# HGRN chunk-local scores computed as small diagonal and paired blocks, with a compact accumulator, compact masks and a resized layout pad

A Trainium2 kernel in Tile, reviewed for correctness before it was run.

## The reference

~~~python
import math
import jax
import jax.numpy as jnp
from jax import lax
import numpy as np
D_MODEL = 1024
BATCH = 1
SEQ = 256
DEPTH = 1
DEC_BATCH = 1
DEC_SEQ = 2048
PAST_LEN = 512
GRID_W = 64
MIX_W = D_MODEL
GROUP_W = MIX_W // 4
N_IN_BLOCKS = 10
D_FF = 4 * D_MODEL
EPS = 1e-6
F_MIN = 1e-30
ADA_CHUNKS = 6
CONV_K = 31
CONV_PAD = CONV_K // 2
GM_CHUNK = 128
GM_HEADS = 4
GM_HD = GROUP_W // GM_HEADS
HG_HEADS = 4
HG_DK = GROUP_W // HG_HEADS
HG_CHUNK = 64
S5_IN = 16
S5_GROUPS = GROUP_W // S5_IN
S5_P = 64
POS_BASE = 10000.0
kernel_name = 'hybrid_diffusion_ctx_prefix_step'
def rms_norm(x, g):
    xf = x.astype(jnp.float32)
    y = xf * lax.rsqrt(jnp.mean(jnp.square(xf), axis=-1, keepdims=True) + EPS)
    return (y * g.astype(jnp.float32)).astype(x.dtype)
def layer_norm(x, g, b):
    xf = x.astype(jnp.float32)
    mu = jnp.mean(xf, axis=-1, keepdims=True)
    var = jnp.mean(jnp.square(xf - mu), axis=-1, keepdims=True)
    y = (xf - mu) * lax.rsqrt(var + EPS)
    return (y * g.astype(jnp.float32) + b.astype(jnp.float32)).astype(x.dtype)
def grid_pos_embed(n_tokens, dtype):
    rows = n_tokens // GRID_W
    r, col = jnp.meshgrid(jnp.arange(rows, dtype=jnp.float32), jnp.arange(GRID_W, dtype=jnp.float32), indexing='ij')
    r = r.reshape(-1)
    col = col.reshape(-1)
    quarter = D_MODEL // 4
    freq = jnp.exp(-math.log(POS_BASE) * jnp.arange(quarter, dtype=jnp.float32) / quarter)
    ar = r[:, None] * freq
    ac = col[:, None] * freq
    return jnp.concatenate([jnp.sin(ar), jnp.cos(ar), jnp.sin(ac), jnp.cos(ac)], axis=-1).astype(dtype)
def conformer_conv(a_val, a_gate, w, b, ln_g, ln_b):
    u = a_val * jax.nn.sigmoid(a_gate)
    u = lax.conv_general_dilated(u, w[:, None, :].astype(u.dtype), window_strides=(1,),
                                 padding=[(CONV_PAD, CONV_PAD)], dimension_numbers=('NWC', 'WIO', 'NWC'),
                                 feature_group_count=GROUP_W)
    return jax.nn.silu(layer_norm(u + b, ln_g, ln_b))
def chunk_gmlp(u, v, g, ws, bs):
    bsz, t, _ = u.shape
    n = t // GM_CHUNK
    vh = rms_norm(v, g).reshape(bsz, n, GM_CHUNK, GM_HEADS, GM_HD)
    sv = jnp.einsum('hts,bnshd->bnthd', ws, vh) + jnp.transpose(bs)[None, None, :, :, None]
    return u * sv.reshape(bsz, t, GROUP_W)
def hgrn_scan(q, k, v, log_f, s0):
    bsz, t, h, _ = q.shape
    n = t // HG_CHUNK
    def chunks(a):
        return jnp.moveaxis(a.reshape(bsz, n, HG_CHUNK, h, a.shape[-1]), 1, 0)
    lower = jnp.tril(jnp.ones((HG_CHUNK, HG_CHUNK), dtype=bool))[None, :, :, None, None]
    def step(S, inp):
        qc, kc, vc, lf = inp
        b = jnp.cumsum(lf, axis=1)
        b_end = b[:, -1]
        inter = jnp.einsum('blhk,bhkv->blhv', qc * jnp.exp(b), S)
        diff = jnp.minimum(b[:, :, None] - b[:, None, :], 0.0)
        decay = jnp.where(lower, jnp.exp(diff), 0.0)
        scores = jnp.einsum('bthk,bshk,btshk->bhts', qc, kc, decay)
        intra = jnp.einsum('bhts,bshv->bthv', scores, vc)
        S = jnp.exp(b_end)[..., None] * S + jnp.einsum('bshk,bshv->bhkv', kc * jnp.exp(b_end[:, None] - b), vc)
        return S, inter + intra
    s_end, o = lax.scan(step, s0, (chunks(q), chunks(k), chunks(v), chunks(log_f)))
    return jnp.moveaxis(o, 0, 1).reshape(bsz, t, h, v.shape[-1]), s_end
def hgrn_mixer(zq, zi, zg, zf_fwd, zf_bwd, lb_fwd, lb_bwd, norm_g, s0):
    bsz, t, _ = zq.shape
    def heads(a):
        return a.astype(jnp.float32).reshape(bsz, t, HG_HEADS, HG_DK)
    q = jax.nn.silu(heads(zq))
    v = heads(zi)
    def forget(zf, lb):
        lb = lb.astype(jnp.float32).reshape(HG_HEADS, HG_DK)
        f = lb + (1.0 - lb) * jax.nn.sigmoid(heads(zf))
        return jnp.log(jnp.maximum(f, F_MIN)), 1.0 - f
    lf_f, k_f = forget(zf_fwd, lb_fwd)
    lf_b, k_b = forget(zf_bwd, lb_bwd)
    s0 = s0.astype(jnp.float32)
    o_f, s_f = hgrn_scan(q, k_f, v, lf_f, s0[:, 0])
    o_b, s_b = hgrn_scan(jnp.flip(q, 1), jnp.flip(k_b, 1), jnp.flip(v, 1), jnp.flip(lf_b, 1), s0[:, 1])
    o = o_f + jnp.flip(o_b, 1)
    o = rms_norm(o, norm_g.reshape(HG_HEADS, HG_DK)).reshape(bsz, t, GROUP_W)
    out = o * jax.nn.silu(zg.astype(jnp.float32))
    return out.astype(zq.dtype), jnp.stack([s_f, s_b], axis=1)
def s5_scan(u, a_re, a_im, log_dt, b_re, b_im, c_re, c_im, s0_re, s0_im):
    A = lax.complex(a_re, a_im)
    dt = jnp.exp(log_dt)[:, None]
    a_bar = jnp.exp(A * dt)
    b_bar = ((a_bar - 1.0) / A)[..., None] * lax.complex(b_re, b_im)
    bu = jnp.einsum('gpc,btgc->btgp', b_bar, u.astype(jnp.complex64))
    a_seq = jnp.broadcast_to(a_bar, bu.shape)
    def compose(earlier, later):
        return later[0] * earlier[0], later[0] * earlier[1] + later[1]
    a_cum, h = lax.associative_scan(compose, (a_seq, bu), axis=1)
    h = h + a_cum * lax.complex(s0_re, s0_im)[:, None]
    y = jnp.einsum('gcp,btgp->btgc', lax.complex(c_re, c_im), h).real
    return y, h[:, -1]
def s5_mixer(zu, a_re, a_im, log_dt, b_re, b_im, c_re, c_im, d, glu_w, glu_b, s0_re, s0_im):
    bsz, t, _ = zu.shape
    f32 = lambda a: a.astype(jnp.float32)
    u = f32(zu).reshape(bsz, t, S5_GROUPS, S5_IN)
    def run(i, uu):
        return s5_scan(uu, f32(a_re[i]), f32(a_im[i]), f32(log_dt[i]), f32(b_re[i]), f32(b_im[i]),
                       f32(c_re[i]), f32(c_im[i]), f32(s0_re[:, i]), f32(s0_im[:, i]))
    y_f, h_f = run(0, u)
    y_b, h_b = run(1, jnp.flip(u, 1))
    y = (y_f + jnp.flip(y_b, 1)).reshape(bsz, t, GROUP_W) + f32(d) * f32(zu)
    y = jax.nn.gelu(y)
    out = y * jax.nn.sigmoid(jnp.dot(y, f32(glu_w)) + f32(glu_b))
    h_end = jnp.stack([h_f, h_b], axis=1)
    return out.astype(zu.dtype), jnp.real(h_end), jnp.imag(h_end)
def token_mixing(h, hg_s0, s5_s0_re, s5_s0_im, P, l):
    z = jnp.dot(h, P['w_in'][l])
    a_val, a_gate, g_u, g_v, h_q, h_i, h_g, h_ff, h_fb, s5_u = jnp.split(z, N_IN_BLOCKS, axis=-1)
    o_conv = conformer_conv(a_val, a_gate, P['conv_w'][l], P['conv_b'][l], P['conv_ln_g'][l], P['conv_ln_b'][l])
    o_gm = chunk_gmlp(g_u, g_v, P['gmlp_norm_g'][l], P['gmlp_ws'][l], P['gmlp_bs'][l])
    o_hg, hg_end = hgrn_mixer(h_q, h_i, h_g, h_ff, h_fb, P['hgrn_lb'][0, l], P['hgrn_lb'][1, l],
                              P['hgrn_norm_g'][l], hg_s0)
    o_s5, s5_re, s5_im = s5_mixer(s5_u, P['s5_a_re'][l], P['s5_a_im'][l], P['s5_log_dt'][l], P['s5_b_re'][l],
                                  P['s5_b_im'][l], P['s5_c_re'][l], P['s5_c_im'][l], P['s5_d'][l],
                                  P['s5_glu_w'][l], P['s5_glu_b'][l], s5_s0_re, s5_s0_im)
    mixed = jnp.concatenate([o_conv, o_gm, o_hg, o_s5], axis=-1)
    return jnp.dot(mixed, P['w_out'][l]), hg_end, s5_re, s5_im
def trunk_layer(x, cond, hg_s0, s5_s0_re, s5_s0_im, P, l):
    ada = jnp.dot(jax.nn.silu(cond), P['ada_w'][l]) + P['ada_b'][l]
    sh1, sc1, g1, sh2, sc2, g2 = jnp.split(ada[:, None, :], ADA_CHUNKS, axis=-1)
    h = rms_norm(x, P['norm1_g'][l]) * (1.0 + sc1) + sh1
    mix, hg_end, s5_re, s5_im = token_mixing(h, hg_s0, s5_s0_re, s5_s0_im, P, l)
    x = x + g1 * mix
    h = rms_norm(x, P['norm2_g'][l]) * (1.0 + sc2) + sh2
    x = x + g2 * jnp.dot(jnp.square(jax.nn.relu(jnp.dot(h, P['mlp_w1'][l]))), P['mlp_w2'][l])
    return x, hg_end, s5_re, s5_im
def setup_inputs(seed: int = 0) -> dict:
    key = jax.random.key(seed)
    keys = list(jax.random.split(key, 48))
    def nrm(shape, scale):
        return scale * jax.random.normal(keys.pop(), shape, jnp.float32)
    def gain(shape):
        return 1.0 + nrm(shape, 0.02)
    L = DEPTH
    inputs = {}
    inputs['x_prompt'] = nrm((BATCH, SEQ, D_MODEL), 1.0)
    inputs['x_sample'] = nrm((DEC_BATCH, DEC_SEQ, D_MODEL), 1.0)
    inputs['state_hgrn'] = nrm((DEC_BATCH, L, 2, HG_HEADS, HG_DK, HG_DK), 0.5)
    inputs['state_s5_re'] = nrm((DEC_BATCH, L, 2, S5_GROUPS, S5_P), 0.3)
    inputs['state_s5_im'] = nrm((DEC_BATCH, L, 2, S5_GROUPS, S5_P), 0.3)
    inputs['c'] = nrm((DEC_BATCH, D_MODEL), 1.0)
    inputs['c_ctx'] = nrm((D_MODEL,), 1.0)
    inputs['norm1_g'] = gain((L, D_MODEL))
    inputs['norm2_g'] = gain((L, D_MODEL))
    inputs['ada_w'] = nrm((L, D_MODEL, ADA_CHUNKS * D_MODEL), 0.5 * D_MODEL ** -0.5)
    inputs['ada_b'] = nrm((L, ADA_CHUNKS * D_MODEL), 0.02)
    inputs['w_in'] = nrm((L, D_MODEL, N_IN_BLOCKS * GROUP_W), D_MODEL ** -0.5)
    inputs['conv_w'] = nrm((L, CONV_K, GROUP_W), CONV_K ** -0.5)
    inputs['conv_b'] = nrm((L, GROUP_W), 0.02)
    inputs['conv_ln_g'] = gain((L, GROUP_W))
    inputs['conv_ln_b'] = nrm((L, GROUP_W), 0.02)
    inputs['gmlp_norm_g'] = gain((L, GROUP_W))
    inputs['gmlp_ws'] = nrm((L, GM_HEADS, GM_CHUNK, GM_CHUNK), GM_CHUNK ** -0.5)
    inputs['gmlp_bs'] = nrm((L, GM_HEADS, GM_CHUNK), 0.02)
    inputs['hgrn_lb_logits'] = nrm((2, L, GROUP_W), 0.1)
    inputs['hgrn_norm_g'] = gain((L, GROUP_W))
    inputs['s5_a_re'] = -0.5 + nrm((L, 2, S5_GROUPS, S5_P), 0.01)
    inputs['s5_a_im'] = math.pi * jnp.arange(S5_P, dtype=jnp.float32) + nrm((L, 2, S5_GROUPS, S5_P), 0.01)
    inputs['s5_log_dt'] = jax.random.uniform(keys.pop(), (L, 2, S5_GROUPS), jnp.float32,
                                             math.log(1e-3), math.log(1e-1))
    inputs['s5_b_re'] = nrm((L, 2, S5_GROUPS, S5_P, S5_IN), (2 * S5_IN) ** -0.5)
    inputs['s5_b_im'] = nrm((L, 2, S5_GROUPS, S5_P, S5_IN), (2 * S5_IN) ** -0.5)
    inputs['s5_c_re'] = nrm((L, 2, S5_GROUPS, S5_IN, S5_P), (2 * S5_P) ** -0.5)
    inputs['s5_c_im'] = nrm((L, 2, S5_GROUPS, S5_IN, S5_P), (2 * S5_P) ** -0.5)
    inputs['s5_d'] = nrm((L, GROUP_W), 0.5)
    inputs['s5_glu_w'] = nrm((L, GROUP_W, GROUP_W), GROUP_W ** -0.5)
    inputs['s5_glu_b'] = nrm((L, GROUP_W), 0.02)
    inputs['w_out'] = nrm((L, MIX_W, D_MODEL), MIX_W ** -0.5)
    inputs['mlp_w1'] = nrm((L, D_MODEL, D_FF), D_MODEL ** -0.5)
    inputs['mlp_w2'] = nrm((L, D_FF, D_MODEL), D_FF ** -0.5)
    inputs['final_norm_g'] = gain((D_MODEL,))
    return inputs
def reference(x_prompt, x_sample, state_hgrn, state_s5_re, state_s5_im, c, c_ctx,
              norm1_g, norm2_g, ada_w, ada_b, w_in, conv_w, conv_b, conv_ln_g, conv_ln_b,
              gmlp_norm_g, gmlp_ws, gmlp_bs, hgrn_lb_logits, hgrn_norm_g,
              s5_a_re, s5_a_im, s5_log_dt, s5_b_re, s5_b_im, s5_c_re, s5_c_im, s5_d, s5_glu_w, s5_glu_b,
              w_out, mlp_w1, mlp_w2, final_norm_g):
    lb_soft = jax.nn.softmax(hgrn_lb_logits.astype(jnp.float32), axis=1)
    hgrn_lb = jnp.cumsum(lb_soft, axis=1) - lb_soft[:, :1]
    P = {'norm1_g': norm1_g, 'norm2_g': norm2_g, 'ada_w': ada_w, 'ada_b': ada_b, 'w_in': w_in,
         'conv_w': conv_w, 'conv_b': conv_b, 'conv_ln_g': conv_ln_g, 'conv_ln_b': conv_ln_b,
         'gmlp_norm_g': gmlp_norm_g, 'gmlp_ws': gmlp_ws, 'gmlp_bs': gmlp_bs,
         'hgrn_lb': hgrn_lb, 'hgrn_norm_g': hgrn_norm_g,
         's5_a_re': s5_a_re, 's5_a_im': s5_a_im, 's5_log_dt': s5_log_dt, 's5_b_re': s5_b_re,
         's5_b_im': s5_b_im, 's5_c_re': s5_c_re, 's5_c_im': s5_c_im, 's5_d': s5_d,
         's5_glu_w': s5_glu_w, 's5_glu_b': s5_glu_b, 'w_out': w_out, 'mlp_w1': mlp_w1, 'mlp_w2': mlp_w2}
    xp = x_prompt
    bp = xp.shape[0]
    hg_zero = jnp.zeros((bp, 2, HG_HEADS, HG_DK, HG_DK), jnp.float32)
    s5_zero = jnp.zeros((bp, 2, S5_GROUPS, S5_P), jnp.float32)
    cond_ctx = c_ctx[None, :]
    hg_states, s5_re_states, s5_im_states = [], [], []
    for l in range(DEPTH):
        xp, hg_end, s5_re, s5_im = trunk_layer(xp, cond_ctx, hg_zero, s5_zero, s5_zero, P, l)
        hg_states.append(hg_end)
        s5_re_states.append(s5_re)
        s5_im_states.append(s5_im)
    y_prompt = rms_norm(xp, final_norm_g)
    new_state_hgrn = jnp.stack(hg_states, axis=1).astype(x_prompt.dtype)
    new_state_s5_re = jnp.stack(s5_re_states, axis=1).astype(x_prompt.dtype)
    new_state_s5_im = jnp.stack(s5_im_states, axis=1).astype(x_prompt.dtype)
    xs = x_sample + grid_pos_embed(x_sample.shape[1], x_sample.dtype)[None]
    for l in range(DEPTH):
        xs, _, _, _ = trunk_layer(xs, c, state_hgrn[:, l], state_s5_re[:, l], state_s5_im[:, l], P, l)
    y_sample = rms_norm(xs, final_norm_g)
    return (y_prompt, y_sample, new_state_hgrn, new_state_s5_re, new_state_s5_im)
_first_inputs = setup_inputs
def setup_inputs(seed=0):
    import zlib
    import numpy as np
    out = dict(_first_inputs(seed))
    spreads = {}
    factors = {'state_hgrn': 8.0,
     'state_s5_re': 8.0,
     'state_s5_im': 8.0,
     'norm2_g': 6.465,
     'conv_b': 8.0,
     'conv_ln_g': 8.0,
     'conv_ln_b': 8.0,
     'gmlp_norm_g': 8.0,
     'gmlp_bs': 8.0,
     'hgrn_norm_g': 8.0,
     's5_a_re': 4.432,
     's5_c_re': 8.0,
     's5_c_im': 8.0,
     's5_glu_w': 8.0,
     's5_glu_b': 8.0,
     'final_norm_g': 2.735}
    for name, (base, spread) in spreads.items():
        noise = np.random.default_rng([zlib.crc32(name.encode()), seed]).standard_normal(out[name].shape)
        drawn = base * np.exp(spread * noise) if base else spread * noise
        out[name] = jnp.asarray(drawn.astype(out[name].dtype))
    for name, factor in factors.items():
        out[name] = (out[name] * factor).astype(out[name].dtype)
    return out
_narrow_inputs = setup_inputs
def setup_inputs(seed=0):
    out = dict(_narrow_inputs(seed))
    wider = {'state_hgrn': 9.47,
     'conv_ln_g': 6.9,
     'conv_ln_b': 6.36,
     'gmlp_norm_g': 3.96,
     'gmlp_bs': 4.25,
     'hgrn_norm_g': 7.1,
     's5_a_re': 4.43,
     's5_glu_b': 12.0}
    for name, times in wider.items():
        mean = out[name].mean()
        out[name] = (mean + times * (out[name] - mean)).astype(out[name].dtype)
    return out
_drawn_inputs = setup_inputs
def setup_inputs(seed=0):
    import zlib
    import numpy as np
    out = dict(_drawn_inputs(seed))
    spreads = {}
    factors = {'s5_glu_b': 4.16}
    for name, (base, spread) in spreads.items():
        noise = np.random.default_rng([zlib.crc32(name.encode()), seed]).standard_normal(out[name].shape)
        drawn = base * np.exp(spread * noise) if base else spread * noise
        out[name] = jnp.asarray(drawn.astype(out[name].dtype))
    for name, factor in factors.items():
        out[name] = (out[name] * factor).astype(out[name].dtype)
    return out
~~~

## The kernel before

This version passed the check below.

Parts that the change does not touch are left out, as marked.

~~~python
import math
from contextlib import ExitStack
import numpy as np
import concourse.bass as bass
import concourse.tile as tile
from concourse import mybir
from concourse._compat import with_exitstack
F32 = mybir.dt.float32
F32R = mybir.dt.float32r
I32 = mybir.dt.int32
AF = mybir.ActivationFunctionType
ALU = mybir.AluOpType
AX = mybir.AxisListType
PSUM = bass.MemoryType.PSUM
DRAM = bass.MemoryType.DRAM
D_MODEL = 1024
GW = 256
GRID_W = 64
EPS = 1e-6
F_MIN = 1e-30
CONV_K = 31
PAD = 15
HEADS = 4
DK = 64
S5G = 16
S5L = 8
CTX = 256
LAT = 2048
TOK = CTX + LAT
JC = CTX // S5L
JL = LAT // S5L
J = JC + JL
CH = 128
NCH = TOK // CH
TWO_PI = 2.0 * math.pi
BLOCKS = [(0, 256, 0)] + [(256 + 512 * i, 512, 1) for i in range(4)]
DEFER = (1, 3)
AHEAD = 2
X0 = 3132
ROT = ((0, 1, 2, 3), (0, 1))
# ... lines 41 to 57 left out
def trunk_kernel(ctx, tc, I, O):
    nc = tc.nc
    V, A, G, PE, SP = nc.vector, nc.scalar, nc.gpsimd, nc.tensor, nc.sync
    dram = ctx.enter_context(tc.tile_pool(name="dram", bufs=1, space=DRAM))
    cst = ctx.enter_context(tc.tile_pool(name="cst", bufs=1))
    wts = ctx.enter_context(tc.tile_pool(name="wts", bufs=1))
    act = ctx.enter_context(tc.tile_pool(name="act", bufs=1))
# ... lines 65 to 69 left out
    def pg():
        return psums["g"].tile([128, 512], F32, tag="pg", name=nm("pg"))
    def pa():
        return psums["a"].tile([128, 512], F32, tag="pa", name=nm("pa"))
    def pb():
        return psums["b"].tile([128, 512], F32, tag="pb", name=nm("pb"))
    def pdd():
        return psums["d"].tile([128, 512], F32, tag="pd", name=nm("pd"))
    def psc():
        return psums["s"].tile([128, 1024], F32, tag="ps", name=nm("psc"))
    def f32(ap):
        return ap.bitcast(F32)
    def const(name, shape, src, dt=F32, pool=None, q=None):
        t = (pool or cst).tile(shape, dt, tag=name, name=name)
        (q or SP).dma_start(t, src)
        return t
    s5p = cst.tile([128, 3, 16], F32, tag="s5p", name="s5p")
# ... lines 87 to 93 left out
    ones = cst.tile([128, 128], F32, tag="ones", name="ones")
    V.memset(ones, 1.0)
    hones = cst.tile([128, 128], F32, tag="hones", name="hones")
# ... lines 97 to 99 left out
    hind = cst.tile([128, 2], F32, tag="hind", name="hind")
    V.tensor_copy(hind, hones[:, 0:128:64])
    epsb = cst.tile([128, 1], F32, tag="epsb", name="epsb")
    V.memset(epsb, EPS)
    lb = cst.tile([128, 4], F32, tag="lb", name="lb")
    omlb = cst.tile([128, 4], F32, tag="omlb", name="omlb")
    lbt = cst.tile([128, 4], F32, tag="lbt", name="lbt")
# ... lines 107 to 114 left out
    def wtile():
        return wts.tile([128, 2, 1024], F32R, tag="whl", name=nm("whl"), bufs=4)
# ... lines 117 to 127 left out
    def load_unit(src, pool_only=True, every=3):
        raw = wts.tile([128, 1024], F32, tag="wraw", name=nm("wraw"), bufs=3)
# ... lines 130 to 132 left out
    def kept_unit(name, i, pool_only=True, every=3, keep=True):
# ... lines 134 to 137 left out
        raw = wts.tile([128, 1024], F32, tag="wraw", name=nm("wraw"), bufs=3)
# ... lines 139 to 152 left out
    csil = cst.tile([128, 8, 2], F32, tag="csil", name="csil")
    A.activation(csil, cond, AF.Sigmoid)
    V.tensor_tensor(csil, csil, cond, ALU.mult)
    adaT = cst.tile([128, 48, 2], F32, tag="adaT", name="adaT")
    gs1 = cst.tile([128, 2, 8], F32, tag="gs1", name="gs1")
    gs2 = cst.tile([128, 2, 8], F32, tag="gs2", name="gs2")
    def dt_(name, shape, dt=F32):
        return dram.tile(shape, dt, tag=name, name=name)
    NB = len(BLOCKS)
# ... lines 162 to 172 left out
    def xblock(pool, b, bufs=1, w=None, halves=1, engs=None, pos=False):
        t0, n, _ = BLOCKS[b]
        x8 = pool.tile([128, 8, w or n], F32, tag="x8", name=nm("x8"), bufs=bufs)
# ... lines 176 to 192 left out
    def rms_rstd(pool, x8, n, eng=None, ps=None, cols=False):
        acc = None
        for k in range(8):
            sq = pool.tile([128, x8.shape[2]], F32, tag="sq", name=nm("sq"), bufs=2)
# ... lines 197 to 210 left out
    def rstd_rows(n, scale, ps, heads=1, in_place=False, sums=None):
        m = n // 128
        r = act.tile([128, 8], F32, tag="rcol", name=nm("rcol"), bufs=2)[:, :m * heads]
# ... lines 214 to 222 left out
        rstd = act.tile([128, 512], F32, tag="rstd", name=nm("rstd"), bufs=2)
# ... lines 224 to 228 left out
    def rstd_of(ps, n, scale, in_place=False):
        A.activation(ps[:, :n], ps[:, :n], AF.Sqrt, bias=epsb, scale=scale)
        rstd = ps if in_place else act.tile([128, 512], F32, tag="rstd", name=nm("rstd"), bufs=2)
        V.reciprocal(rstd[:, :n], ps[:, :n])
        return rstd
    def hl(pool, w=512):
        hi = pool.tile([128, w], F32R, tag="hi", name=nm("hi"))
        lo = pool.tile([128, w], F32R, tag="lo", name=nm("lo"))
        return hi, lo
    def modulate1(pool, hpool, x8, n, rstd, gain, shift, k, w=512, t=None):
        if t is None:
            t = pool.tile([128, w], F32, tag="hm", name=nm("hm"), bufs=2)
# ... lines 241 to 247 left out
    rt8 = cst.tile([128, 16], F32, tag="rt8", name="rt8")
# ... lines 249 to 261 left out
    def s5_small(sp):
        def sm(tag, shape=(128, 16)):
            return sp.tile(list(shape), F32, tag=tag, name=nm(tag))
# ... lines 265 to 288 left out
        MAGIC = 12582912.0
# ... lines 290 to 292 left out
        def reduce_angle(r, th, kk):
# ... lines 294 to 297 left out
            V.scalar_tensor_tensor(r, kk, -C3, r, ALU.mult, ALU.add)
            V.tensor_scalar(r, r, 3.1415925, -3.1415925, ALU.min, ALU.max)
        def sincos(si, co, cm1, r):
            A.activation(si, r, AF.Sin)
# ... lines 302 to 341 left out
        V.memset(pc[1][:, :, 0:1], 0.0)
        for t_, off, one in ((pb, 0, (u8r.unsqueeze(2), u8i.unsqueeze(2))),
                             (pc, 1, (pb[0][:, :, 15:16], pb[1][:, :, 15:16]))):
            for i in range(2):
                V.tensor_copy(t_[i][:, :, off:off + 1], one[i])
            m = 1
            while m < (16 if off == 0 else 15):
                m2 = min(m, 15 - m) if off else m
                tmp = sm("tP", (128, 16, 16))[:, :, :m2]
                cmul(V, [x[:, :, off + m:off + m + m2] for x in t_], [x[:, :, off:off + m2] for x in t_],
                     [x[:, :, off + m - 1:off + m].to_broadcast([128, 16, m2]) for x in t_], tmp)
                m *= 2
        SP.dma_start(smD, pk)
        return cfr, cfi, pw, pb, pc
    def s5_tables(sp, scr, small):
        def sm(tag, shape=(128, 16)):
            return sp.tile(list(shape), F32, tag=tag, name=nm(tag))
# ... lines 359 to 364 left out
        k0 = sm("k0", (128, 16, 16))[64:80]
        V.tensor_tensor(k0, ident[64:80, 64:80].unsqueeze(1).to_broadcast([16, 16, 16]),
                        sd.unsqueeze(2).to_broadcast([16, 16, 16]), ALU.mult)
        bzs = [sm(f"bz{i}", (128, 2, 4, 96)) for i in range(2)]
        for bz in bzs:
            G.memset(bz, 0.0)
        pwd = sm("pwd", (128, 3, 2, 4, 2, 4))
        for i, m in enumerate((1, 2, 4)):
            for ri in range(2):
                A.activation(pwd[:, i, ri], pw[m][ri].rearrange("p (q g) -> p q g", g=4).unsqueeze(2)
                             .to_broadcast([128, 4, 2, 4]), AF.Copy)
        ph = sm("wtr", (128, 4, 2, 128))
        ph = ph.rearrange("p g r m -> p (g r m)")
        pv = [ph[:, 512 * i:512 * i + 512].rearrange("p (g j) -> p g j", j=JC) for i in range(2)]
        for i in range(2):
            A.activation(pv[i][:, :, 0:16], pb[i], AF.Copy)
        cmul(G, [x[:, :, 16:32] for x in pv], pb, [x[:, :, 1:2].to_broadcast([128, 16, 16]) for x in pc],
             sm("tC", (128, 16, 16)))
        SP.dma_start(phcD, ph)
        def cm(o, a, br, bi, g_, n):
            t = [sm(x, (128, 512))[:, :2 * g_ * n].rearrange("p (r g n) -> p r g n", r=2, n=n) for x in ("tA", "tB")]
            for t_, b_ in zip(t, (br, bi)):
                V.tensor_tensor(t_, a, b_.unsqueeze(1).unsqueeze(3).to_broadcast([128, 2, g_, n]), ALU.mult)
            V.tensor_tensor(o[:, 0], t[0][:, 0], t[1][:, 1], ALU.subtract)
            V.tensor_tensor(o[:, 1], t[0][:, 1], t[1][:, 0], ALU.add)
        for q in range(4):
            gs = slice(4 * q, 4 * q + 4)
            t = scr[:, q % 2].rearrange("p (r g n) -> p r g n", r=2, g=8)
            cm(t[:, :, 0:4, 0:16], bc2[:, 0, :, gs, :], cfr[:, gs], cfi[:, gs], 4, 16)
# ... lines 394 to 403 left out
            for ri in range(2):
# ... lines 405 to 407 left out
                ps = psums["t" if q < 2 else "u"].tile([128, 512], F32, tag="pt", name=nm("pt"))
# ... lines 409 to 413 left out
            for ri in range(2):
                sc = 1.0 if ri == 0 else -1.0
                A.activation(cp[0:64, :, ri, :].rearrange("p g (t c) -> p g t c", t=8), ev[ri][0:64, :, 1:9, :],
                             AF.Copy, scale=sc)
                A.activation(cp[64:128, :, ri, :].rearrange("p g (t c) -> p g t c", t=8),
                             ev[ri][64:128, :, 8:0:-1, :], AF.Copy, scale=sc)
            SP.dma_start(tabD[gs, :, 384:640].rearrange("g p f -> p g f"), cp.rearrange("p g r m -> p g (r m)"))
            bz = bzs[q % 2]
            for lo_, hi_, o_ in ((0, 64, 0), (64, 128, 32), (0, 128, 64)):
                for ri in range(2):
                    V.tensor_scalar(bz[lo_:hi_, ri, :, o_:o_ + 16], t[lo_:hi_, ri, 0:4, 0:16],
                                    -1.0 if ri else 1.0, None, ALU.mult)
            ks = sm("ks", (64, 4, 8, 16))
            ps = psums["t" if q < 2 else "u"].tile([128, 512], F32, tag="pt", name=nm("pt"))
# ... lines 428 to 442 left out
    def ada_late(ap_):
        c32 = cond32(ap_)
        for q in range(16):
            aws = []
            for r in range(2):
                aw = ap_.tile([128, 4, 256], F32, tag="awt", name=nm("awt"), bufs=2)
                SP.dma_start(aw, I["ada_w1"][q, :, 4 * r:4 * r + 4, :])
                aws.append(aw)
            ada_unit(pb(), aws, c32, ap_, slice(16 + 2 * q, 18 + 2 * q))
            if q == 11:
                for c in range(2):
                    V.scalar_tensor_tensor(gs2[:, c, :], adaT[:, 32:40, c], 1.0, n2g, ALU.add, ALU.mult)
            yield
    tot = cst.tile([128, 4, NCH], F32, tag="tot", name="tot")
# ... lines 457 to 476 left out
    def t_out(b, i, ps, vt, p1):
        A.activation(vt[:, i, :], ps[:, 0:256], AF.Copy)
        st = p1.tile([128, 256], F32, tag="st", name=nm("st"), bufs=2)
# ... lines 480 to 483 left out
    def vt_tile(p1):
        return p1.tile([128, 4, 256], F32, tag="vt", name=nm("vt"), bufs=2)
    def q_out(b, ps, p1):
        n = BLOCKS[b][1]
        qn = p1.tile([128, 512], F32, tag="qn", name=nm("qn"))
# ... lines 489 to 491 left out
    def f_tile(p1):
        return p1.tile([128, 1024], F32, tag="f", name=nm("f"), bufs=2)
    def f_out(b, h, ps, f):
# ... lines 495 to 497 left out
        A.activation(v, v, AF.Identity, bias=lb[:, h:h + 1], scale=omlb[:, h:h + 1])
    def pass1_t(b, hs, p1):
        us = [kept_unit("w_p1t", i) for i in range(4)]
        vt = vt_tile(p1)
        for i in range(BLOCKS[b][1] // CH):
            ps = pg()
            for k in range(8):
                wh, wl = (x[:, (k % 2) * 512:(k % 2) * 512 + 512] for x in us[k // 2])
                gemm_tm(ps, 512, [x[:, i * 128:(i + 1) * 128] for x in hs[k]], wh, wl, k == 0, k == 7)
            t_out(b, i, ps, vt, p1)
        return vt
    def pass1_g(b, pair, hs, p1):
        n = BLOCKS[b][1]
        ps = pg()
        gemm_cm(ps, n, kept_unit("w_p1c", 3 * pair), hs)
        qn = q_out(b, ps, p1)
        f = f_tile(p1)
        for hh in range(2):
            ps = pg()
# ... lines 517 to 519 left out
    def cond32(rpool):
        c32 = rpool.tile([128, 8, 32], F32, tag="c32", name=nm("c32"))
# ... lines 522 to 524 left out
    def ada_unit(pt, aws, c32, rpool, blocks):
# ... lines 526 to 529 left out
        row = rpool.tile([128, 256], F32, tag="row", name=nm("row"))
        A.activation(row, pt[:, 0:256], AF.Copy)
        for j in range(2):
            PE.matmul(pt[:, 256 + 2 * j:258 + 2 * j], row[:, j * 128:(j + 1) * 128], sel, start=True, stop=True)
        V.tensor_tensor(adaT[:, blocks, :], pt[:, 256:260].rearrange("p (j c) -> p j c", j=2),
                        adab[:, blocks].unsqueeze(2).to_broadcast([128, 2, 2]), ALU.add)
    def first_block(b, adap, xp, hp, p1):
        t0, n, c = BLOCKS[b]
        m = n // CH
        w = 512 + 2 * 128
        def load(k):
            aw = adap.tile([128, 8, 256], F32, tag="aw", name=nm("aw"), bufs=2)
            SP.dma_start(aw, I["ada_w0"][k])
            raw = wts.tile([128, 1024], F32, tag="wraw", name=nm("wraw"), bufs=3)
# ... lines 544 to 547 left out
        c32 = cond32(adap)
        x8 = xblock(xp, b, w=512, halves=4, engs=(V, G, V), pos=True)
        loads = [load(k) for k in range(4)]
        yield
        ps = pg()
        for k in range(0, 8, 2):
            sq = [xp.tile([128, 512], F32, tag=tag, name=nm("sq"), bufs=2) for tag in ("sq", "hm")]
# ... lines 555 to 562 left out
        def ready(k):
            aw, raw = loads[k]
            ada_unit(pa(), (aw[:, 0:4], aw[:, 4:8]), c32, adap, slice(k, k + 9, 8))
            V.scalar_tensor_tensor(gs1[:, :, k], adaT[:, 8 + k, :], 1.0, n1g[:, k:k + 1].to_broadcast([128, 2]),
                                   ALU.add, ALU.mult)
            hs.append(modulate1(xp, hp, x8, n, rstd, gs1[:, c, :], adaT[:, 0:8, c], k))
            ws_.append(split_unit(raw, True, w))
        ready(0)
        for k in range(8):
# ... lines 572 to 574 left out
            if k == 0:
                pts = [psums["w"].tile([128, 512], F32, tag="pw", name=nm("pw")) for _ in range(m - 1)] + [pg()]
# ... lines 577 to 580 left out
            for i in range(2):
                ws = slice(512 + 128 * i, 640 + 128 * i)
                PE.matmul(pcs[i][:, :n], hi[:, ws], hs[k][0][:, :n], start=k == 0, stop=False)
                PE.matmul(pcs[i][:, :n], hi[:, ws], hs[k][1][:, :n], start=False, stop=False)
                PE.matmul(pcs[i][:, :n], lo[:, ws], hs[k][0][:, :n], start=False, stop=k == 7)
            if k + 4 < 8:
                loads.append(load(k + 4))
        state0.append((b, pts, pcs, hs, p1))
    state0 = []
    def first_out():
        b, pts, pcs, hs, p1 = state0[0]
        m, n = len(pts), BLOCKS[b][1]
        pass1_save(b, hs)
        vt = vt_tile(p1)
        qn = q_out(b, pcs[0], p1)
        f = f_tile(p1)
        f_out(b, 0, pcs[1], f)
        for i in (m - 1,) + tuple(range(m - 1)):
            t_out(b, i, pts[i], vt, p1)
        ps = pg()
        gemm_cm(ps, n, kept_unit("w_p1c", 2), hs)
# ... lines 602 to 604 left out
    def hgrn_local(b, pair, qn, f, vt, p1, qz, Sx, masks_):
        t0, n, c = BLOCKS[b]
        n2 = 2 * n
        m = n // CH
        m2 = 2 * m
        c0 = t0 // CH
        def w(tag):
            return p1.tile([128, 1024], F32, tag=tag, name=nm(tag), bufs=2)
        kt, q, at = w("kt"), w("q"), w("at")
        f = f[:, :n2]
        for hh in range(2):
            for d in range(2):
                SP.dma_start(q[64 * d:64 * d + 64, hh * n:(hh + 1) * n], qn[hh * 64:hh * 64 + 64, :n])
        G.tensor_scalar(kt[:, :n2], f, -1.0, 1.0, ALU.mult, ALU.add)
        V.tensor_scalar(f, f, F_MIN, None, ALU.max)
        sc = psc()
        for i in range(m2):
            s_ = slice(i * 128, i * 128 + 128)
            PE.matmul(sc[:, s_], kt[:, s_], q[:, s_], start=True, stop=True)
        V.tensor_tensor(q[:, :n2], q[:, :n2], f, ALU.mult)
        A.activation(at[:, :n2], sc[:, :n2], AF.Copy)
        yield
        tcur = f
        tnx = p1.tile([128, 768], F32, tag="tnx", name=nm("tnx"), bufs=2)
        a3 = at[:, :n2].rearrange("p (m t) -> p m t", t=128)
        for lv in range(7):
            cs = 1 << lv
            mm = n2 // (2 * cs)
            def v4(t, lo_, hi_, half):
                return t[lo_:hi_, :n2].rearrange("p (m two c) -> p m two c", two=2, c=cs)[:, :, half, :]
            tv = tcur.rearrange("p (m two) -> p m two", two=2)
            def tb(lo_, hi_, half):
                return tv[lo_:hi_, :, half:half + 1].to_broadcast([64, mm, cs])
            if lv < len(qz):
                z = qz[lv]
            else:
                z = p1.tile([128, 1024], F32, tag="qzr", name=nm("qzr"), bufs=2)
                G.memset(v4(z, 0, 64, 0), 0.0)
                G.memset(v4(z, 64, 128, 1), 0.0)
            A.activation(v4(z, 0, 64, 1), v4(q, 0, 64, 1), AF.Copy)
            A.activation(v4(z, 64, 128, 0), v4(q, 64, 128, 0), AF.Copy)
            sc = psc()
            hm = mm // 2
            for hh in range(2):
                for i in range(hh * m, hh * m + m):
                    s_ = slice(i * 128, i * 128 + 128)
                    PE.matmul(sc[:, s_], kt[:, s_], z[:, s_], start=True, stop=True)
                hs_ = slice(hh * hm, hh * hm + hm)
                for eng, lo_, hi_, half in ((V, 0, 64, 0), (G, 64, 128, 1)):
                    kv = v4(kt, lo_, hi_, half)[:, hs_, :]
                    eng.tensor_tensor(kv, kv, tb(lo_, hi_, 1 - half)[:, hs_, :], ALU.mult)
            V.tensor_tensor(v4(q, 0, 64, 1), v4(q, 0, 64, 1), tb(0, 64, 0), ALU.mult)
            V.tensor_tensor(v4(q, 64, 128, 0), v4(q, 64, 128, 0), tb(64, 128, 1), ALU.mult)
            if lv == 6:
                V.tensor_tensor(tot[:, 2 * pair:2 * pair + 2, c0:c0 + m],
                                tv[:, :, 0].rearrange("p (h m) -> p h m", h=2),
                                tv[:, :, 1].rearrange("p (h m) -> p h m", h=2), ALU.mult)
            else:
                nxt = tnx[:, 512 * (lv % 2):512 * (lv % 2) + mm]
                V.tensor_tensor(nxt, tv[:, :, 0], tv[:, :, 1], ALU.mult)
                tcur = nxt
            s3 = sc[:, :n2].rearrange("p (m t) -> p m t", t=128)
            if lv >= 5:
                for o_ in range(0, 128, cs):
                    x_ = o_ ^ cs
                    A.activation(a3[o_:o_ + cs, :, x_:x_ + cs], s3[o_:o_ + cs, :, x_:x_ + cs], AF.Copy)
            else:
                V.copy_predicated(a3, masks_[:, lv, :].unsqueeze(1).to_broadcast([128, m2, 128]), s3)
            yield
        SP.dma_start(qD[b][:, 2 * pair:2 * pair + 2, :], q[:, :n2].rearrange("p (h t) -> p h t", h=2))
        pt = psc()
        for i in range(m2):
            PE.transpose(pt[:, i * 128:i * 128 + 128], kt[:, i * 128:i * 128 + 128], ident)
        A.activation(kt[:, :n2], pt[:, :n2], AF.Copy)
        po = psc()
        for i in range(m):
            for hh in range(2):
                h = 2 * pair + hh
                PE.matmul(po[hh * 64:hh * 64 + 64, i * 128:i * 128 + 128], vt[:, i, h * 64:h * 64 + 64],
                          at[:, hh * n + i * 128:hh * n + i * 128 + 128], start=True, stop=True)
        ol = at
        A.activation(ol[:, :n], po[:, :n], AF.Copy)
        SP.dma_start(oD[b][:, pair, :], ol[:, :n])
        for hh in range(2):
            h = 2 * pair + hh
            for i in range(m):
                o_ = 512 + (hh * m + i) * 64
                PE.matmul(po[:, o_:o_ + 64], kt[:, hh * n + i * 128:hh * n + i * 128 + 128],
                          vt[:, i, h * 64:h * 64 + 64], start=True, stop=True)
        pd = po[:, 512:512 + m2 * 64].rearrange("p (h m v) -> p h m v", h=2, v=64)
        St, i0 = (Sx[0], 0) if b == 0 else (Sx[1], c0 - CTX // CH)
        A.activation(St[0:64, 2 * pair:2 * pair + 2, i0 + 2:i0 + 2 + m, :], pd[0:64], AF.Copy)
# ... lines 697 to 719 left out
    def s5_io(sp):
        s0 = sp.tile([128, 2, 16], F32, tag="s0", name="s0")
# ... lines 722 to 724 left out
    def s5_ctx(sp, phc, rtc):
        def w(tag):
            return sp.tile([128, 16, JC], F32, tag=tag, name=nm(tag))
        u = w("u")
        pu = pdd()
        for q in range(4):
            zc = sp.tile([JC, 8, 64], F32, tag="zc", name=nm("zc"), bufs=2)
            SP.dma_start(zc, s5uD[0][:, 64 * q:64 * q + 64].rearrange("(j s) c -> j s c", s=8))
            uc = sp.tile([JC, 4, 128], F32, tag="uc", name=nm("uc"))
# ... lines 734 to 740 left out
        for q in range(4):
            ta = sp.tile([128, 4, 256], F32, tag="ta", name=nm("ta"), bufs=2)
            SP.dma_start(ta, tabD[4 * q:4 * q + 4, :, 128:384].rearrange("g p f -> p g f"))
            for gq in range(4):
                g = 4 * q + gq
                for ri in range(2):
                    PE.matmul(pds[ri][:, g * JC:(g + 1) * JC], ta[:, gq, 128 * ri:128 * ri + 128], u[:, g, :],
                              start=True, stop=True)
        d = [w("dr"), w("di")]
        for ri in range(2):
# ... lines 751 to 769 left out
        so = sp.tile([128, 2, 16], F32, tag="so", name="so")
        e = JC - 1
        for ri, (x, y_, op) in enumerate(((m[0], m[1], ALU.subtract), (m[2], m[3], ALU.add))):
            o = hh[ri]
            V.tensor_tensor(so[:, ri, :].unsqueeze(2), x[:, :, e:JC], y_[:, :, e:JC], op)
            V.memset(o[0:64, :, 0:1], 0.0)
            V.memset(o[64:128, :, e:JC], 0.0)
# ... lines 777 to 782 left out
        for q in range(4):
            tb = sp.tile([128, 4, 384], F32, tag="tb", name=nm("tb"), bufs=2)
# ... lines 785 to 790 left out
        for qh in range(2):
            yc = sp.tile([128, 4, 256], F32, tag="ta", name=nm("yc"), bufs=2)
# ... lines 793 to 800 left out
    def s5_lat(sp, s0):
        pk = sp.tile([128, 72 * 16], F32, tag="pk", name="pk2")
        SP.dma_start(pk, smD)
        _, _, _, pb, pc = s5_pack(pk)
        for q in range(4):
            cs = slice(64 * q, 64 * q + 64)
            zl = sp.tile([128, 2, 8, 64], F32, tag="zl", name=nm("zl"))
            for a in range(2):
                SP.dma_start(zl[:, a], s5uD[1][1024 * a:1024 * a + 1024, cs].rearrange("(j s) c -> j s c", s=8))
            ul = sp.tile([128, 2, 4, 128], F32, tag="ul", name=nm("ul"))
            for a in range(2):
                A.activation(ul[:, a].rearrange("j g (s c) -> j s g c", s=8),
                             zl[:, a].rearrange("j s (g c) -> j s g c", g=4), AF.Copy)
            yl = sp.tile([128, 2, 8, 64], F32, tag="yl", name=nm("yl"))
            for gq in range(4):
                g = 4 * q + gq
                def w(tag, bufs=2):
                    return sp.tile([128, JL], F32, tag=tag, name=nm(tag), bufs=bufs)
                tab = sp.tile([128, 640], F32, tag="tab", name=nm("tab"), bufs=2)
                SP.dma_start(tab, tabD[g])
                ph = sp.tile([128, 2, JL], F32, tag="ph", name=nm("ph"), bufs=2)
                v = [ph[:, ri, :].rearrange("p (a b) -> p a b", a=16) for ri in range(2)]
                cmul(G, v, [x[:, g, :].unsqueeze(1).to_broadcast([128, 16, 16]) for x in pb],
                     [x[:, g, :].unsqueeze(2).to_broadcast([128, 16, 16]) for x in pc],
                     sp.tile([128, 16, 16], F32, tag="tC", name=nm("tC")))
                ps = pdd()
# ... lines 827 to 831 left out
                for ri in range(2):
                    PE.matmul(ps[:, JL * ri:JL * ri + JL], tab[:, 128 + 128 * ri:256 + 128 * ri], u,
                              start=True, stop=True)
                d2 = sp.tile([128, 2, JL], F32, tag="d", name=nm("d"), bufs=2)
                pv = ps.rearrange("p (r j) -> p r j", r=2)
# ... lines 837 to 847 left out
                gg = sp.tile([128, 2, JL], F32, tag="d", name=nm("gg"), bufs=2)
                for ri in range(2):
                    V.tensor_tensor_scan(gg[:, ri, :], rt8[:, g:g + 1].to_broadcast([128, JL]), m[2 * ri],
                                         s0[:, ri, g:g + 1], ALU.mult, ALU.add)
                m = rot(gg, ROT[1])
                hh = sp.tile([128, 2, JL], F32, tag="hh", name=nm("hh"), bufs=2)
# ... lines 854 to 860 left out
                for a in range(2):
                    as_ = slice(128 * a, 128 * a + 128)
                    PE.matmul(ps[:, as_], u[:, as_], tab[:, 0:128], start=True, stop=False)
                    PE.matmul(ps[:, as_], hh[:, 0, as_], tab[:, 384:512], start=False, stop=False)
                    PE.matmul(ps[:, as_], hh[:, 1, as_], tab[:, 512:640], start=False, stop=True)
                A.activation(yl[:, :, :, 16 * gq:16 * gq + 16],
                             ps[:, :JL].rearrange("j (a s c) -> j a s c", a=2, s=8), AF.Copy)
                yield
            for a in range(2):
                SP.dma_start(s5yD[1][1024 * a:1024 * a + 1024, cs].rearrange("(j s) c -> j s c", s=8), yl[:, a])
    def s5_out(b, sp):
        t0, n, _ = BLOCKS[b]
        yt = sp.tile([128, n // 128, 256], F32, tag="ytk", name=nm("ytk"))
# ... lines 874 to 876 left out
        for hf in range(2):
# ... lines 878 to 880 left out
            y = sp.tile([128, n], F32, tag=f"yo{hf}", name=nm("yo"))
            A.activation(y[:, :n], ps[:, :n], AF.Copy)
            t = sp.tile([128, n], F32, tag="gt", name=nm("gt"))
# ... lines 884 to 890 left out
        for hf in range(2):
# ... lines 892 to 894 left out
            sg = sp.tile([128, n], F32, tag="gt", name=nm("sgd"))
# ... lines 896 to 898 left out
    def pass2(b, p2, hp, hs, Sx, gates, gmg, gmw, gmb):
# ... lines 900 to 909 left out
        def w(tag, bufs=1):
            return p2.tile([128, 512], F32, tag=tag, name=nm(tag), bufs=bufs)
# ... lines 912 to 923 left out
        vraw = p2.tile([128, 4, 256], F32, tag="vraw", name=nm("vraw"), bufs=1)
        sr = p2.tile([128, 16], F32, tag="sr", name=nm("sr"))
# ... lines 926 to 942 left out
        for pair in range(2):
# ... lines 944 to 948 left out
            for i in range(m):
                for hh in range(2):
                    h = 2 * pair + hh
                    PE.matmul(psv[hh * 64:hh * 64 + 64, i * 128:i * 128 + 128],
                              vraw[:, i, h * 64:h * 64 + 64], gmw[:, h, :], start=True, stop=True)
            sv = w("uv", 2)
            V.tensor_tensor(sv[:, :n].rearrange("p (m t) -> p m t", t=128),
                            psv[:, :n].rearrange("p (m t) -> p m t", t=128),
                            gmb[:, pair, :].unsqueeze(1).to_broadcast([128, m, 128]), ALU.add)
            V.tensor_tensor(sv[:, :n], sv[:, :n], ug[:, :n], ALU.mult)
            SP.dma_start(mixD[b][:, 2 + pair, :], sv[:, :n])
# ... lines 960 to 968 left out
    def hgrn_out(b, pair, p2, sg, Sx):
# ... lines 970 to 972 left out
        def w(tag, bufs=1):
            return p2.tile([128, 512], F32, tag=tag, name=nm(tag), bufs=bufs)
# ... lines 975 to 980 left out
        for i in range(m):
            for hh in range(2):
                PE.matmul(po[hh * 64:hh * 64 + 64, i * 128:i * 128 + 128], St[:, 2 * pair + hh, i0 + i + 1, :],
                          qe[hh][:, i * 128:i * 128 + 128], start=True, stop=True)
        V.tensor_tensor(ol[:, :n], po[:, :n], ol[:, :n], ALU.add)
        sq = w("ws", 2)
        A.activation(sq[:, :n], ol[:, :n], AF.Square)
        pn = pa()
        PE.matmul(pn[:, :n], hones, sq[:, :n], start=True, stop=True)
        rstd = rstd_of(pn, n, 1.0 / DK, True)
        V.scalar_tensor_tensor(ol[:, :n], ol[:, :n], hgg[:, pair:pair + 1], rstd[:, :n], ALU.mult, ALU.mult)
        G.tensor_tensor(ol[:, :n], ol[:, :n], sg[:, :n], ALU.mult)
        SP.dma_start(mixD[b][:, 4 + pair, :], ol[:, :n])
    def conv(b, p2):
        t0, n, c = BLOCKS[b]
        u2 = p2.tile([128, 2, n + 2 * PAD], F32, tag="u2", name=nm("u2"), bufs=1)
# ... lines 997 to 1005 left out
        def w(tag, bufs=1):
            return p2.tile([128, n], F32, tag=tag, name=nm(tag), bufs=bufs)
# ... lines 1008 to 1016 left out
        ps = pb()
        PE.matmul(ps[:, :n], ones, s[:, :n], start=True, stop=True)
        sq = [w("ct", 2), w("ct", 2)]
        for i in range(2):
# ... lines 1021 to 1023 left out
        ps = pb()
        PE.matmul(ps[:, :n], ones, sq[0][:, :n], start=True, stop=True)
        rstd = rstd_of(ps, n, 1.0 / GW, True)
        for i in range(2):
            V.tensor_tensor(acc[i][:, :n], acc[i][:, :n], rstd[:, :n], ALU.mult)
# ... lines 1029 to 1033 left out
    def tmp(p3, n):
        return p3.tile([128, n], F32, tag="t", name=nm("t"), bufs=4)
# ... lines 1036 to 1071 left out
    def mlp_down(b, quart, fs, x8, tick, os=range(8), ts=None):
        t0, n, c = BLOCKS[b]
        ts = ts or slice(0, n)
        n = ts.stop - ts.start
        for o in os:
# ... lines 1077 to 1081 left out
    def final(b, x8, p3, ts=None):
        t0 = BLOCKS[b][0]
        ts = ts or slice(0, BLOCKS[b][1])
        n = ts.stop - ts.start
        xs = x8[:, :, ts]
# ... lines 1087 to 1093 left out
    posr = cst.tile([128, 4, 32], F32, tag="posr", name="posr")
    posc = cst.tile([128, 4, 64], F32, tag="posc", name="posc")
    n2g = cst.tile([128, 8], F32, tag="n2g", name="n2g")
    fng = cst.tile([128, 8], F32, tag="fng", name="fng")
    cvw = cst.tile([128, 2, 31], F32, tag="cvw", name="cvw")
    cvb = cst.tile([128, 2], F32, tag="cvb", name="cvb")
    lng = cst.tile([128, 2], F32, tag="lng", name="lng")
    lnb = cst.tile([128, 2], F32, tag="lnb", name="lnb")
    hgg = cst.tile([128, 2], F32, tag="hgg", name="hgg")
    glub = cst.tile([128, 2], F32, tag="glub", name="glub")
# ... lines 1104 to 1113 left out
    def pool(stack, name, bufs=1, side="left"):
        return stack.enter_context(tc.tile_pool(name=name, bufs=bufs, side=side))
    def psum(stack, **banks):
        for key, n in banks.items():
            psums[key] = stack.enter_context(tc.tile_pool(name=nm("ps" + key), bufs=n, space=PSUM))
# ... lines 1119 to 1125 left out
    edge = pool(ctx, "edge", side="right").tile([128, 8], F32, tag="edge", name="edge")
# ... lines 1127 to 1129 left out
    scr = spool.tile([128, 2, 2304], F32, tag="Sl", name="scr")
    hp = None
    with ExitStack() as e1:
# ... lines 1133 to 1156 left out
        Sx = [spool.tile([128, 4, 4, 64], F32, tag="Sc", name="Sc"),
              spool.tile([128, 4, LAT // CH + 2, 64], F32, tag="Sl", name="Sl")]
# ... lines 1159 to 1166 left out
                    state[1] = pass1_t(b, state[0], p1a)
                g_ = pass1_g(b, pair, state[0], p1a)
            vt = state[1]
            if pair == 1 and i // 2 + 1 < NB:
                state[0] = pass1_h(P1_ORDER[i // 2 + 1], xp, hp, state[2])
                if i // 2 + 2 < NB:
                    state[2] = pass1_x(P1_ORDER[i // 2 + 2], xp)
                else:
                    ex.close()
            return g_ + (vt,)
        ready = [prep(0), prep(1)]
        p1 = pool(e1, "p1")
        masks_ = const("masks", [128, 5, 128], I["masks"], I32, p1, SP)
        qz = [p1.tile([128, 1024], F32, tag=f"qz{lv}", name=f"qz{lv}") for lv in range(3)]
        for z in qz:
            G.memset(z, 0.0)
        prev = None
        for i in range(2 * NB):
            cur = hgrn_local(P1_ORDER[i // 2], i % 2, *ready[i], p1, qz, Sx, masks_)
            for _ in range(5):
                step(cur)
                if prev:
                    step(prev)
            prev = cur
            if i == 0:
# ... lines 1192 to 1196 left out
        p2 = pool(e2, "p2", side="right")
        gm = [const("gmg", [128, 256], I["gmlp_norm_g"], F32, p2, SP),
              const("gmw", [128, 4, 128], I["gmlp_ws"], F32, p2, SP),
              const("gmb", [128, 2, 128], I["gmlp_bs"], F32, p2, SP)]
        def all2():
            gates = []
# ... lines 1203 to 1213 left out
    def x0():
        return Carve(x0p.tile([128, X0], F32, tag="x0", name=nm("x0")))
    gluw = lcst.tile([128, 2, 256], F32, tag="gluw", name="gluw")
# ... lines 1217 to 1220 left out
    phc = sk.tile([128, 2, 16, JC], F32, tag="phc", name="phc")
    SP.dma_start(phc.rearrange("p r g j -> p (r g j)"), phcD)
    phc = [phc[:, 0], phc[:, 1]]
    rtc = sk.tile([128, 16, JC], F32, tag="rtc", name="rtc")
    s0 = s5_io(sk)
    V.tensor_copy(rtc, rt8.unsqueeze(2).to_broadcast([128, 16, JC]))
    V.memset(rtc[:, :, 0:1], 0.0)
    late = ada_late(pool(e3, "adal"))
# ... lines 1229 to 1258 left out
    class Sq:
        def tile(self, shape, dt, tag, name, bufs):
            return p2.tile([128, 512], F32, tag="uv", name=name, bufs=2)
# ... lines 1262 to 1267 left out
    hms = cv1.tile([128, 2, 512 + 2 * PAD], F32, tag="u2", name="hms")
    h2 = mlp_in(0, x8, rstd, p30, h30, [hms[:, i, 0:256] for i in range(2)])
    for q in range(3):
        fs = mlp_up(0, q, h2, p30, h30, tick)
        mlp_down(0, q, fs, x8, tick)
    run(s5)
    run(late)
    e3.close()
    e5 = ExitStack()
    psum(e5, b=4)
    p3 = pool(e5, "p3")
    with ExitStack() as e:
        s5_out(1, pool(e, "so1"))
    pad = pool(e5, "pad").tile([128, 16], F32, tag="pad", name="pad")
    G.memset(pad, 0.0)
    h3a = pool(e5, "h3a", 9)
    fs = mlp_up(0, 3, h2, p30, h30, none)
    nxt = mix_out(1, p3, h3a, none)
    nxt = nxt[0], mlp_in(1, *nxt, p3, h3a)
    mlp_down(0, 3, fs, x8, none)
    final(0, x8, p30)
    e4.close()
    h3b = pool(e5, "h3b", 11, side="right")
    so = pool(e5, "so", side="right")
    for b in range(1, NB):
        x8, h2 = nxt
        for q in range(4):
# ... lines 1295 to 1301 left out
            if q == 3 and b == NB - 1:
                for ts in (slice(0, 256), slice(256, 512)):
                    mlp_down(b, q, fs, x8, none, range(8), ts)
                    final(b, x8, p3, ts)
# ... lines 1306 to 1310 left out
        else:
            final(b, x8, p3)
    e5.close()
def _layout(x):
    f = np.float32
    c = {}
    A = lambda n: np.asarray(x[n])
# ... lines 1318 to 1363 left out
    c["sel"] = np.tile(np.eye(32, 2, dtype=f), (4, 1))
    s, t = np.arange(128)[:, None], np.arange(128)[None, :]
    lv = np.zeros((128, 128), np.int32)
    for i in range(7):
        lv[((s >> i) != (t >> i)) & ((s >> (i + 1)) == (t >> (i + 1)))] = i + 1
    c["masks"] = np.stack([(lv == i + 1).astype(np.int32) for i in range(5)], 1)
    freq = np.exp(f(-math.log(10000.0)) * np.arange(256, dtype=f) / f(256))
    def table(n):
# ... lines 1372 to 1377 left out
_OUTS = {"yT": (1024, TOK), "hgrn": (128, 4, 64), "s5_re": (128, 16), "s5_im": (128, 16)}
def kernel(**inputs):
# ... lines 1380 to 1384 left out
    for name, a in laid.items():
        arrays[f"in_{name}_dram"] = a
        I[name] = nc.dram_tensor(f"in_{name}_dram", a.shape, mybir.dt.from_np(a.dtype), kind="ExternalInput").ap()
    for name, shape in _OUTS.items():
        O[name] = nc.dram_tensor(f"out_{name}_dram", shape, F32, kind="ExternalOutput").ap()
    with tile.TileContext(nc, schedule_with_timeline_sim=True) as tc:
        trunk_kernel(tc, I, O)
    r = _run(nc, [arrays], core_ids=[0]).results[0]
# ... lines 1393 to 1399 left out
~~~

## The change

The chunk-local HGRN scores were computed as full 128×128 products at every level, although each level keeps only part of them. This version computes only the blocks that are kept: 32×32 diagonal blocks for the initial product and levels 0 to 4, 32×32 paired blocks for level 5, and 64×64 paired blocks for level 6. Levels 0 to 4 are merged in a small tile `al` with masks cut to 32 columns, and the result is placed in `at` after level 4. The pad before `h3a` is resized to suit the new layout.

~~~diff
--- before.py
+++ after.py
@@ -616,14 +616,20 @@
             for d in range(2):
                 SP.dma_start(q[64 * d:64 * d + 64, hh * n:(hh + 1) * n], qn[hh * 64:hh * 64 + 64, :n])
         G.tensor_scalar(kt[:, :n2], f, -1.0, 1.0, ALU.mult, ALU.add)
         V.tensor_scalar(f, f, F_MIN, None, ALU.max)
+        al = p1.tile([128, 256], F32, tag="al", name=nm("al"), bufs=2)
+        def score(sc, i, z, c, x):
+            for j in range(128 // c):
+                s_, t_ = (slice(i * 128 + c * r, i * 128 + c * r + c) for r in (j, j ^ x))
+                PE.matmul(sc[c * j:c * j + c, c * i:c * i + c], kt[:, s_], z[:, t_], start=True, stop=True)
+        def blocks(sc, c):
+            return sc[:, :c * m2].rearrange("p (m t) -> p m t", t=c)
         sc = psc()
         for i in range(m2):
-            s_ = slice(i * 128, i * 128 + 128)
-            PE.matmul(sc[:, s_], kt[:, s_], q[:, s_], start=True, stop=True)
+            score(sc, i, q, 32, 0)
         V.tensor_tensor(q[:, :n2], q[:, :n2], f, ALU.mult)
-        A.activation(at[:, :n2], sc[:, :n2], AF.Copy)
+        A.activation(al[:, :32 * m2], sc[:, :32 * m2], AF.Copy)
         yield
         tcur = f
         tnx = p1.tile([128, 768], F32, tag="tnx", name=nm("tnx"), bufs=2)
         a3 = at[:, :n2].rearrange("p (m t) -> p m t", t=128)
@@ -646,10 +652,9 @@
             sc = psc()
             hm = mm // 2
             for hh in range(2):
                 for i in range(hh * m, hh * m + m):
-                    s_ = slice(i * 128, i * 128 + 128)
-                    PE.matmul(sc[:, s_], kt[:, s_], z[:, s_], start=True, stop=True)
+                    score(sc, i, z, max(32, cs), lv >= 5)
                 hs_ = slice(hh * hm, hh * hm + hm)
                 for eng, lo_, hi_, half in ((V, 0, 64, 0), (G, 64, 128, 1)):
                     kv = v4(kt, lo_, hi_, half)[:, hs_, :]
                     eng.tensor_tensor(kv, kv, tb(lo_, hi_, 1 - half)[:, hs_, :], ALU.mult)
@@ -662,15 +667,18 @@
             else:
                 nxt = tnx[:, 512 * (lv % 2):512 * (lv % 2) + mm]
                 V.tensor_tensor(nxt, tv[:, :, 0], tv[:, :, 1], ALU.mult)
                 tcur = nxt
-            s3 = sc[:, :n2].rearrange("p (m t) -> p m t", t=128)
             if lv >= 5:
                 for o_ in range(0, 128, cs):
                     x_ = o_ ^ cs
-                    A.activation(a3[o_:o_ + cs, :, x_:x_ + cs], s3[o_:o_ + cs, :, x_:x_ + cs], AF.Copy)
+                    A.activation(a3[o_:o_ + cs, :, x_:x_ + cs], blocks(sc, cs)[o_:o_ + cs], AF.Copy)
             else:
-                V.copy_predicated(a3, masks_[:, lv, :].unsqueeze(1).to_broadcast([128, m2, 128]), s3)
+                V.copy_predicated(blocks(al, 32), masks_[:, lv, :].unsqueeze(1).to_broadcast([128, m2, 32]),
+                                  blocks(sc, 32))
+            if lv == 4:
+                for o_ in range(0, 128, 32):
+                    A.activation(a3[o_:o_ + 32, :, o_:o_ + 32], blocks(al, 32)[o_:o_ + 32], AF.Copy)
             yield
         SP.dma_start(qD[b][:, 2 * pair:2 * pair + 2, :], q[:, :n2].rearrange("p (h t) -> p h t", h=2))
         pt = psc()
         for i in range(m2):
@@ -1175,9 +1183,11 @@
                     ex.close()
             return g_ + (vt,)
         ready = [prep(0), prep(1)]
         p1 = pool(e1, "p1")
-        masks_ = const("masks", [128, 5, 128], I["masks"], I32, p1, SP)
+        masks_ = p1.tile([128, 5, 32], I32, tag="masks", name="masks")
+        for o_ in range(0, 128, 32):
+            SP.dma_start(masks_[o_:o_ + 32], I["masks"][o_:o_ + 32, :, o_:o_ + 32])
         qz = [p1.tile([128, 1024], F32, tag=f"qz{lv}", name=f"qz{lv}") for lv in range(3)]
         for z in qz:
             G.memset(z, 0.0)
         prev = None
@@ -1277,9 +1287,9 @@
     psum(e5, b=4)
     p3 = pool(e5, "p3")
     with ExitStack() as e:
         s5_out(1, pool(e, "so1"))
-    pad = pool(e5, "pad").tile([128, 16], F32, tag="pad", name="pad")
+    pad = pool(e5, "pad").tile([128, 112], F32, tag="pad", name="pad")
     G.memset(pad, 0.0)
     h3a = pool(e5, "h3a", 9)
     fs = mlp_up(0, 3, h2, p30, h30, none)
     nxt = mix_out(1, p3, h3a, none)
~~~

## The check

The check is the build for the chip, then a run in the instruction-level simulator with its race detector on. The run must end, and the outputs must be finite and agree with the reference within bounds. The ways it can end:

A. it passes
B. a data race: two accesses to the same memory (SBUF, PSUM or DRAM) that nothing orders, a PSUM bank conflict among them
C. a semaphore race: a wait that different increments can meet, or an increment or clear that is not ordered with a wait and can change what the wait sees
D. deadlock or hang: instructions wait on each other for ever, whether the build finds the cycle, the simulator stops, or the run times out
E. NaN or inf turns up in an output or on the way
F. wrong values: finite, but they differ from the reference by more than the check allows
G. a read of memory that was never written or still holds another tile's data, or an access out of bounds
H. the build refuses the kernel: no space, an operand or instruction that the hardware rules do not allow, or a check of the builder such as low-precision accumulation
I. the chip stops the program with an error

## The review, before the run

**Coverage of `at`.** This is the first risk, because the old code filled all of `at` at the start and the new code does not. `al` is copied to `a3[o_:o_ + 32, :, o_:o_ + 32]` at `lv == 4`, which gives the four diagonal 32-blocks. Level 5 writes `x_ = o_ ^ 32`, the other half of each 64-block. Level 6 writes `x_ = o_ ^ 64` with 64 rows and 64 columns. Together these cover every column of all 128 rows for each of the `m2` chunks, so the later matmul reads nothing unwritten.

**Block indices.** `score` puts `kt` block `j` against `z` block `j ^ x` at partitions `c*j` and columns `c*i`.
- Initial product and levels 0 to 4: c=32 and x=0 or False, so the diagonal blocks result.
- Level 5: `max(32, 32)` = 32 and x=True, so block 0 meets 1 and block 2 meets 3. Rows `o_` therefore hold columns `o_ ^ 32`, as the copy expects.
- Level 6: c=64 and j in {0, 1}, which matches `o_ ^ 64`.

**PSUM extents.** With n=512, m2=8, so the used columns are 256, or 512 at level 6. Both lie in the first bank of the `psc()` tile, and no 32- or 64-column output crosses a bank. All 128 partitions of `sc[:, :c*m2]` are written before they are read, for m2=4 as well. Every matmul has `start=True, stop=True`. By the PSUM page of the Trainium skill, that clears written bits but not data, so neighbouring finished blocks survive. The old code also put several such groups in one bank.

**Masks.** `I["masks"]` is (s, level, t). The four DMAs take rows and columns `o_:o_+32`, which is the diagonal block in local coordinates. Levels 0 to 4 are exactly the pairs inside a 32-block, so every off-diagonal element of `al` is replaced once and its diagonal keeps the initial product. Mask, output and data are all [128, m2, 32].

**Slots of `al` (bufs=2).** It is first written in a generator's step 1 and last read in its step 6, which runs in the next iteration of the outer loop. Iteration i+1 therefore holds `al_i` and `al_{i+1}`. `al_{i+2}` comes after every access to `al_i`.

**Slots of `at`.** Its first write moves later, from the initial product to level 4. Its last use, the output DMA and matmuls, stays in the same outer iteration. Residency is shorter and the order of first writes is unchanged, so no cycle appears.

**Ordering.** There is no manual semaphore. `kt` is still read by PE for one `hh` before the Vector and GpSimd updates of that half. `z` is filled before `score`, and the zero halves of `qz` are untouched. The `al` copy follows `copy_predicated` in program order. These are all tile accesses that the framework orders.

**Output partitions.** Fp32 matmuls with M=32 now write at partition 96. The TensorE page of the Trainium skill allows 32-aligned column tiles, 96 included. The earlier version already appears to use this: `c32` is 32 wide, `row` is copied from all 128 partitions of `pt`, and `sel` is `np.tile(np.eye(32, 2), (4, 1))`, which sums four column groups. Those matmul lines are left out, so an explicit position argument there cannot be excluded. The level-5 activations at starts 32 and 96 existed before.

**Space.** `al` adds 2×1024 B and the masks shrink from 2560 to 640 B, a net 128 B per partition in `p1`. The pad grows by 384 B in a later phase. The totals are not visible.

**Numerics.** Each kept element is the same K=128 fp32 dot product as before. Discarded elements outside the kept blocks no longer exist.

The least trusted place is the build: the start at partition 96 without an explicit position, and SBUF room in `p1` and after `pad`. The data flow closes everywhere.

A 0.86, B 0.02, C 0.005, D 0.02, E 0.01, F 0.02, G 0.01, H 0.05, I 0.005

Forecast: A

## The result

The version passed the check. It also gave the right result on a Trainium2 chip.

## Which parts matter

Each of these was run through the same check:

- the change without its part at lines 650 to 651 (from `s_ = slice(i * 128, i * 128 + 128)`) of the kernel before: gave wrong values ("output 0 (1, 256, 1024): relative error 1.046e-01 (under 2e-2 is asked for); farthest at (0, 255, 863): -8.509299278259277 for 3.0554957389831543 / output 1 (1, 2048, 1024): relative error 6.150e-02 (under 2e-2 is asked for); farthest at (0, 223, 957): -26.663402557373047 for -16.8778018951416 / output 2 (1, 1, 2, 4, 64, 64): relative error 2.432e-06 (under 2e-2 is asked for); farthest at (0, 0, 0, 0, 37, 40): 1.5346715450286865 for 1.5346839427947998")
- the change without its part at lines 1179 to 1179 (from `masks_ = const("masks", [128, 5, 128], I["masks"], I32, p1, SP)`) of the kernel before: was refused by the build ("AssertionError: Failed to broadcast [[640, 128], [1, 1], [1, 128]] to [128, 8, 32] /   line 1399, in kernel: trunk_kernel(tc, I, O) /   line 1195, in trunk_kernel: step(cur)")

## Why

The passing run decides that the version holds. The reasons below come from the code, supported by the two runs with a part left out.

**Producer and reader share one layout.** `score` writes block `j` of chunk `i` at `sc[c * j:c * j + c, c * i:c * i + c]`, and `blocks(sc, c)` reads columns `c*i` to `c*i+c` as chunk `i`. For levels 0 to 4, `max(32, cs)` is 32 and `lv >= 5` is False, so the writer leaves the diagonal blocks that `blocks(sc, 32)` expects. For levels 5 and 6, c equals `cs` (32, then 64) and the XOR is 1, so row block `o_` holds the product with column block `o_ ^ cs`, which is the `x_` of the destination.

The first ablation shows that this match is needed. With the full 128-wide product kept in the level loop, chunk 1 of the first rows would be read from columns 32 to 63, which hold chunk 0. That run gave wrong values: relative error 1.046e-01 in output 0 and 6.150e-02 in output 1. Output 2 stayed at 2.432e-06. That fits the code, since the state sums are formed from `kt` and `vt` and never from `sc`.

**Masks match the compact tile.** Masks 0 to 4 select pairs whose highest differing bit is `lv`, so both lie in one 32-block. The four DMAs take `I["masks"][o_:o_ + 32, :, o_:o_ + 32]`, the diagonal block in local columns. With the old 128-wide tile the build stopped at "Failed to broadcast [[640, 128], [1, 1], [1, 128]] to [128, 8, 32]". A slip that kept the width at 32 but took columns 0 to 31 for all four row groups would build. Masks 0 to 4 are zero there for rows 32 and up, so those rows would keep the initial product; not run.

**`at` is fully written.** The opening full copy into `at` is gone. The `lv == 4` copy fills the diagonal 32-blocks, level 5 fills the other half of each 64-block, and level 6 fills the other 64 columns. Together they cover every row and column of each chunk. Without the `lv == 4` copy the later matmul would read bytes that this tile never wrote; not run.

**Slots of `al`.** A generator first writes `al` in step 1 and last reads it in step 6 (level 4). The outer loop gives five steps to the current generator, each followed by one step of the previous one. In code order the step-1 write of the newer `al` therefore comes before the step-6 reads of the older. `bufs=2` gives each its own slot, and a third is written only in the following outer iteration. With `bufs=1` the newer first write would need a slot held until reads later in code; not run.

**PSUM.** Each matmul starts and stops its own group and nothing accumulates across calls. Level 6 with eight chunks uses 512 columns, exactly one bank. The PSUM page of the Trainium skill says that a starting matmul clears written bits and not data, so finished neighbouring blocks stay.

**Build.** The build accepted 32-column outputs starting at partition 96, and the space for `al` and the larger pad.

The evidence does not settle whether `pad` had to be 112 wide, or why, since no run restores 16. Nor does it show whether the change is faster, or how much SBUF room remains.

## On a chip

Here a chip run is reported too: the version gave the right result on a Trainium2 chip, so correctness does not rest on the simulator pass alone. The result gives no timing, so the speed on the chip is not shown.

## The review in hindsight

The forecast was right. The step that decided it was matching the block index in `score` to each reader, level by level ("Level 5: `max(32, 32)` = 32 and x=True, so block 0 meets 1 and block 2 meets 3"), together with the proof that the three sets of copies cover all of `at`. The first ablation confirms that this layout match carries the result.

The review also gave the masks their own check, in local coordinates, and counted the steps of the two interleaved generators to justify `bufs=2` for `al`. Both hold against the code.

Its remaining doubt was the build: the start at partition 96 and SBUF room. It placed that doubt correctly as something the shown lines could not close, and the build accepted both. The review noted that the pad grew by 384 B but did not say what the pad serves; no run shown answers that either.

## What to carry to other kernels

When a full product is replaced by packed blocks, check for every level that the writer's offset and the reader's view use the same block width and the same pairing. One side changed alone gave finite wrong values here, with an output that did not depend on the scores still correct. Check each companion operand, such as a mask, in the packed coordinates: a wrong width was refused by the build.
